# A change to a kernel

A Trainium2 kernel in Tile for eight cores. Each change is traced through the code before it is run; then its result is given, and at the end why.

## The inputs

From the reference program:

~~~python
D_MODEL = 1024
BATCH = 1
SEQ = 256
DEPTH = 2
HEAD_DIM = 64
ROPE_THETA = 10000.0
Q_BLOCK = 128
MLA_HEADS = 4
MLA_NOPE = 64
MLA_ROPE = 32
MLA_V = 64
MLA_Q_LORA = 256
MLA_KV_LORA = 128
MOBA_HEADS = 6
MOBA_BLOCK = 256
MOBA_TOPK = 3
MOBA_Q_CHUNK = 32
DIL_HEADS = 6
DIL_PAIRS = ((128, 1), (512, 4), (2048, 16))
MLA_W = MLA_HEADS * MLA_V
MOBA_W = MOBA_HEADS * HEAD_DIM
DIL_W = DIL_HEADS * HEAD_DIM
MIX_W = MLA_W + MOBA_W + DIL_W
SPLITS = (MLA_Q_LORA, MLA_KV_LORA, MLA_ROPE, 3 * MOBA_W, 3 * DIL_W)
N_IN = sum(SPLITS)
N_EXPERTS = 64
N_GROUPS = 8
EXP_PER_GROUP = N_EXPERTS // N_GROUPS
TOP_K = 2
D_EXPERT = 256
MOE_BLOCK = 128
ALPHA = (2 * DEPTH) ** 0.25
BETA = (8 * DEPTH) ** -0.25
LN_EPS = 1e-5
RMS_EPS = 1e-6
kernel_name = "hymba_mla_moba_dilated_grouped_moe"
_drawn_inputs = setup_float32
def setup_float32(seed: int = 0) -> dict:
    key = jax.random.key(0)
    ks = jax.random.split(key, 17)
    def nrm(k, shape, scale):
        return jax.random.normal(k, shape, jnp.float32) * scale
    x = nrm(ks[0], (BATCH, SEQ, D_MODEL), 1.0)
    col = jnp.concatenate([
        jnp.ones((MLA_Q_LORA + MLA_KV_LORA + MLA_ROPE + 2 * MOBA_W,), jnp.float32),
        jnp.full((MOBA_W,), BETA, jnp.float32),
        jnp.ones((2 * DIL_W,), jnp.float32),
        jnp.full((DIL_W,), BETA, jnp.float32)])
    w_in = nrm(ks[1], (DEPTH, D_MODEL, N_IN), D_MODEL ** -0.5) * col
    mla_q_norm = 1.0 + nrm(ks[2], (DEPTH, MLA_Q_LORA), 0.02)
    mla_w_uq = nrm(ks[3], (DEPTH, MLA_Q_LORA, MLA_HEADS * (MLA_NOPE + MLA_ROPE)), MLA_Q_LORA ** -0.5)
    mla_kv_norm = 1.0 + nrm(ks[4], (DEPTH, MLA_KV_LORA), 0.02)
    kv_col = jnp.tile(jnp.concatenate([jnp.ones((MLA_NOPE,), jnp.float32), jnp.full((MLA_V,), BETA, jnp.float32)]), MLA_HEADS)
    mla_w_ukv = nrm(ks[5], (DEPTH, MLA_KV_LORA, MLA_HEADS * (MLA_NOPE + MLA_V)), MLA_KV_LORA ** -0.5) * kv_col
    w_out = nrm(ks[6], (DEPTH, MIX_W, D_MODEL), MIX_W ** -0.5 * BETA)
    ln1_g = 1.0 + nrm(ks[7], (DEPTH, D_MODEL), 0.02)
    ln1_b = nrm(ks[8], (DEPTH, D_MODEL), 0.02)
    router_w = nrm(ks[9], (D_MODEL, N_EXPERTS), D_MODEL ** -0.5)
    router_b = nrm(ks[10], (N_EXPERTS,), 0.01)
    moe_w1 = nrm(ks[11], (DEPTH, N_EXPERTS, D_MODEL, D_EXPERT), D_MODEL ** -0.5)
    moe_w3 = nrm(ks[12], (DEPTH, N_EXPERTS, D_MODEL, D_EXPERT), D_MODEL ** -0.5)
    moe_w2 = nrm(ks[13], (DEPTH, N_EXPERTS, D_EXPERT, D_MODEL), D_EXPERT ** -0.5 * BETA)
    ln2_g = 1.0 + nrm(ks[14], (DEPTH, D_MODEL), 0.02)
    ln2_b = nrm(ks[15], (DEPTH, D_MODEL), 0.02)
    return {"x": x, "w_in": w_in, "mla_q_norm": mla_q_norm, "mla_w_uq": mla_w_uq,
            "mla_kv_norm": mla_kv_norm, "mla_w_ukv": mla_w_ukv, "w_out": w_out,
            "ln1_g": ln1_g, "ln1_b": ln1_b, "router_w": router_w, "router_b": router_b,
            "moe_w1": moe_w1, "moe_w3": moe_w3, "moe_w2": moe_w2,
            "ln2_g": ln2_g, "ln2_b": ln2_b}
def setup_float32(seed=0):
    import zlib
    import numpy as np
    out = dict(_drawn_inputs(seed))
    spreads = {}
    factors = {'mla_q_norm': 8.0, 'mla_kv_norm': 8.0}
    for name, (base, spread) in spreads.items():
        noise = np.random.default_rng([zlib.crc32(name.encode()), seed]).standard_normal(out[name].shape)
        drawn = base * np.exp(spread * noise) if base else spread * noise
        out[name] = __import__('jax').numpy.asarray(drawn.astype(out[name].dtype))
    for name, factor in factors.items():
        out[name] = (out[name] * factor).astype(out[name].dtype)
    return out
def setup_inputs():
    return {k: jnp.asarray(v).astype(jnp.bfloat16) for k, v in setup_float32(0).items()}
~~~

## The kernel

This version passes the check below. Parts that the changes do not touch are left out, as marked.

~~~python
import math
import ml_dtypes
import numpy as np
import concourse.bass as bass
import concourse.tile as tile
from concourse import mybir
BF = mybir.dt.bfloat16
F16 = mybir.dt.float16
F32 = mybir.dt.float32
U32 = mybir.dt.uint32
AF = mybir.ActivationFunctionType
OP = mybir.AluOpType
AX = mybir.AxisListType
ALPHA = 4 ** 0.25
NEG = -1e30
SLOTS = 64
WBUFS = 8
def input_shard_spec():
    c = ("core_a", "core_b", "hbm")
    return {
        "w_out": (None, c, None),
        "moe_w1": (None, c, None, None),
        "moe_w3": (None, c, None, None),
        "moe_w2": (None, c, None, None),
# ... lines 25 to 31 left out
    h = n // 2
    for j in range(h):
        m[j + h, j] = -1.0
        m[j, j + h] = 1.0
    return m
def _tables():
    eye = np.eye(128, dtype=np.float32)
    q = np.arange(256)[:, None]
    k = np.arange(256)[None, :]
    d = q - k
    causal = np.where(d >= 0, 0.0, NEG)
    cnt = ((d >= 0) & (d <= 128)).astype(int) + ((d >= 0) & (d % 4 == 0)) + ((d >= 0) & (d % 16 == 0))
    dil = np.where(cnt > 0, np.log(np.maximum(cnt, 1)) * 8.0, NEG)
    rot = np.zeros((128, 128), np.float32)
    rot[0:64, 0:64] = _rotm(64)
    rot[64:, 64:] = _rotm(64)
    per, sc = [], []
    for core in range(8):
        mla = core < 2
        bi = np.zeros((128, 128), np.float32) if mla else eye
        uk3 = np.zeros((128, 128), np.float32)
        if mla:
            for h in range(2):
                for i in range(32):
                    uk3[i, 64 * h + (i if i < 16 else i + 16)] = 1.0
        mk = causal if core < 5 else dil
        mask = np.concatenate([mk[0:128, 0:128], mk[128:256, 0:256]], axis=1).astype(np.float32)
        mhi = mask.astype(ml_dtypes.bfloat16).astype(np.float32)
        per.append(np.concatenate([bi, bi @ rot, uk3, uk3 @ rot, mhi, mask - mhi], axis=1))
        cs = np.zeros((2, 128, 256), np.float32)
        if mla:
            c, s = _rope(256, 32)
            for h in range(2):
                for half in range(2):
                    lo = 64 * h + 32 * half
                    cs[0, lo : lo + 16] = c.T
                    cs[1, lo : lo + 16] = s.T
        else:
            c, s = _rope(256, 64)
            cs[0] = np.concatenate([c.T] * 4)
            cs[1] = np.concatenate([s.T] * 4)
        a = np.zeros((128, 516), np.float32)
        a[:, 0] = 1.0 if mla else 0.0
        a[:, 1] = -0.5 if mla else 0.0
        a[:, 2] = 96 ** -0.5 if mla else 0.125
        a[:, 4:260] = cs[0]
        a[:, 260:516] = cs[1]
        sc.append(a)
    per = np.stack(per).astype(ml_dtypes.bfloat16)
    sc = np.stack(sc)
    triu = np.triu(np.ones((128, 128), np.float32), 1)
    sel = np.zeros((128, 2, 32), np.float32)
    selq = np.zeros((128, 128), np.float32)
    bones = np.zeros((128, 128), np.float32)
    for p in range(128):
        sel[p, 0, p % 16] = 1.0
        sel[p, 1, 16 + p % 16] = 1.0
        selq[(p // 16) % 4, p] = 1.0
        for r in range(128):
            if p // 64 == r // 64 and p % 16 == r % 16:
                bones[p, r] = 1.0 / 1024
    iota = np.tile(np.arange(64, dtype=np.float32), (128, 2))
    com = np.concatenate([eye, triu, selq, bones, iota, sel.reshape(128, 64)], axis=1).astype(ml_dtypes.bfloat16)
    return per, sc, com
def kernel(tc, ins, outs):
    nc = tc.nc
    out = outs[0]
    V, S, G, PE, SY = nc.vector, nc.scalar, nc.gpsimd, nc.tensor, nc.sync
    S.preload_act_table_set("natural_log_exp_and_others")
    per_np, sc_np, com_np = _tables()
    per_d = nc.inline_tensor(per_np)
    sc_d = nc.inline_tensor(sc_np)
    com_d = nc.inline_tensor(com_np)
    pid = SY.partition_id()
    nm = (pid + 6) // 8
    base = nm * 160 + nm * pid * 128 + 768 * ((pid + 3) // 8)
    stride_x = nm * 256
    with (
        tc.sbuf_pool(name="const", bufs=1) as cp,
        tc.sbuf_pool(name="work", bufs=1) as wp,
# ... lines 112 to 139 stand in the diff
        triu = com[:, 128:256]
        selq = com[:, 256:384]
        bonesb = com[:, 384:512]
        iota = com[:, 512:640]
# ... lines 144 to 213 stand in the diff
        oQ = [cp.tile([128, 1], F32 if l == 0 else BF, name=f"oQ{l}") for l in range(2)]
        for l in range(2):
            V.memset(oK[l][:], 1.0 / 128)
            V.memset(oQ[l][:], 1.0 / 256)
        pw = psum([128, 256])
        for _ in range(12):
            PE.matmul(pw[:], warm[:, 0:128], warm[:], start=True, stop=True)
        recvA = [[cp.tile([128, 1024], F32 if l == 0 else F16, name=f"recvA{l}{t}") for t in range(2)] for l in range(2)]
        recvB = cp.tile([128, 2, 1024], F16, name="recvB")
        recvG = [cp.tile([128, 2, 9], F16, name=f"recvG{l}") for l in range(2)]
        xT = cp.tile([128, 2048], F16, name="xT")
        xk = xT[:].rearrange("p (R k t a) -> p k t R a", R=8, k=8, t=2)
        xw = xT[:].rearrange("p (R k t a) -> p t k R a", R=8, k=8, t=2)
        for t in range(2):
            pt = psum([128, 8, 128], BF)
            for k in range(8):
                PE.transpose(pt[:, k], x_t[t][:, 128 * k : 128 * k + 128], ident)
# ... lines 231 to 236 stand in the diff
        identf = cp.tile([128, 128], F32, name="identf")
        G.tensor_copy(identf[:], ident)
        identf = identf[:]
        bonesf = cp.tile([128, 128], F32, name="bonesf")
        G.tensor_copy(bonesf[:], bonesb)
        bones = bonesf[:]
# ... lines 243 to 273 stand in the diff
            u["Nk"] = UNk[:].rearrange("p h i -> p (h i)")
            u["V"] = UV[:].rearrange("p h i -> p (h i)")
            us.append(u)
        lng = cp.tile([128, 8, 256], BF, name="lng")
# ... lines 278 to 287 stand in the diff
            PE.matmul(pt[:], ones[0:1, 0:32], rbr[:], start=True, stop=True)
            V.tensor_copy(rbf[:], pt[:])
            G.tensor_scalar(iota2[:], iota, -10000.0, None, OP.add)
        def flat(t):
            return t[:].rearrange("p t d -> p (t d)")
        nx = [0]
        def exchange(dst_t, dst, src_t, src, **kw):
            i = nx[0]
            nx[0] += 1
            rs, ls = tc.alloc_semaphore(f"xr{i}"), tc.alloc_semaphore(f"xl{i}")
            with tc.tile_critical(name=f"x{i}", done={(rs, 16): [dst_t], (ls, 16): [src_t]}):
                G.remote_dma_broadcast_einops(dst, src, remote_sem=rs, local_sem=ls, **kw)
        def layer_norm(recv, res, gi, l):
            hi = recv[0].dtype == F32
            sl = self32 if hi else sel
            pz = psum([128, 256])
            for j in range(4):
                for s in range(2):
                    qq = 2 * (j % 2) + s
# ... lines 307 to 323 stand in the diff
            xb = wp.tile([128, 256], BF if last else F16, name="xb", tag=f"xb{last}", bufs=2)
            xo = wp.tile([128, 256], F32, name="xo", tag="xo", bufs=2)
            outs_ = (xb,) if last else ((xo, xb) if gi == 0 else (xb, xo))
            for o in outs_:
                V.scalar_tensor_tensor(o[:], z[:], rs[:, 1:2], lng[:, 4 * gi + 2 + l], OP.mult, OP.add)
            return xo, xb
# ... lines 330 to 337 stand in the diff
                n = 32 if j == 3 else 128
# ... lines 339 to 344 stand in the diff
                Bh[j] = wp.tile([n, 256], F16, name=f"Bh{j}")
                if hi:
                    Bl[j] = wp.tile([n, 256], F16, name=f"Bl{j}")
                g = gg[0:n, j : j + 1]
                if j == 2:
                    pk = psum([128, 256])
                    PE.matmul(pk[:], oK[l][:], sq[2][:], start=True, stop=True)
                    SK = wp.tile([128, 256], F32, name="SK")
                    S.activation(SK[:], pk[:], AF.Ln, bias=eps[:, 0:1])
                    S.activation(SK[:], SK[:], AF.Exp, scale=expn)
                    if hi:
                        t2 = wp.tile([128, 256], F32, name="t2")
                        V.scalar_tensor_tensor(t2[:], pb[:], g, SK[:], OP.mult, OP.mult)
                        S.copy(Bh[2][:], t2[:])
                        V.tensor_tensor(Bl[2][:], t2[:], Bh[2][:], OP.subtract)
                    else:
                        V.scalar_tensor_tensor(Bh[2][:], pb[:], g, SK[:], OP.mult, OP.mult)
                elif hi:
                    S.activation(Bh[j][:], pb[:], AF.Copy, scale=g)
                    V.scalar_tensor_tensor(Bl[j][:], pb[:], g, Bh[j][:], OP.mult, OP.subtract)
                else:
                    V.tensor_scalar(Bh[j][:], pb[:], g, None, OP.mult)
            halves = (Bh, Bl) if hi else (Bh,)
            def acc(dst, terms):
                n = len(terms) * len(halves)
                i = 0
                for b in halves:
                    for lhs, j in terms:
                        PE.matmul(dst, lhs[0:32] if j == 3 else lhs, b[j][:], start=i == 0, stop=i == n - 1)
                        i += 1
            def rope(pr, nme):
                a = wp.tile([128, 512], F32, name="ra", tag="ra", bufs=2)
                c = wp.tile([128, 256], DT, name="rR", tag=f"{nme}R")
                V.tensor_tensor(a[:], pr[:].rearrange("p a b -> p (a b)"), cs, OP.mult)
                V.tensor_tensor(c[:], a[:, 0:256], a[:, 256:512], OP.add)
                return c
            pq = psum([128, 2, 256])
            acc(pq[:, 0], [(u["R"][0], 0), (u["R"][1], 1)])
            acc(pq[:, 1], [(u["Rr"][0], 0), (u["Rr"][1], 1)])
            qR = rope(pq, "q")
            pkk = psum([128, 2, 256])
            acc(pkk[:, 0], [(bI, 1), (uk3, 3)])
            acc(pkk[:, 1], [(bR, 1), (uk3r, 3)])
            kR = rope(pkk, "k")
            pn = psum([128, 2, 256])
            acc(pn[:, 0], [(u["N"][0], 0), (u["N"][1], 1)])
# ... lines 391 to 396 stand in the diff
                PE.matmul(pss[:, t : t + 1], sq[0][:, ts], oQ[l][:], start=True, stop=False)
                PE.matmul(pss[:, t : t + 1], sq[1][:, ts], oQ[l][:], start=False, stop=True)
            scq = wp.tile([128, 2], F32, name="scq")
# ... lines 400 to 471 stand in the diff
                PE.transpose(pt[:, c], x1[:, 128 * c : 128 * c + 128], identf)
            xr = wp.tile([128, 2, 4, 32], F32, name="xr")
            for c in range(2):
                o = xr[:, c].rearrange("p q (t a) -> p t q a", t=2)
                i = pt[:, c].rearrange("p (t q a) -> p t q a", t=2, q=4)
                if c:
                    V.tensor_copy(o, i)
                else:
                    S.copy(o, i)
            pl = psum([32, 64])
# ... lines 482 to 488 stand in the diff
            V.tensor_tensor(sb[:], s[:], rbf[:], OP.add)
            mx = wp.tile([32, 8, 8], F32, name="mx")
            for g in range(8):
                V.max(mx[:, g], sb[:, 8 * g : 8 * g + 8])
            gs = wp.tile([32, 8], F32, name="gs")
            V.tensor_tensor(gs[:], mx[:, :, 0], mx[:, :, 1], OP.add)
            gm = wp.tile([32, 4], F32, name="gm")
            V.tensor_reduce(gm[:, 0:1], gs[:], AX.X, OP.max)
            oh = wp.tile([32, 8], F32, name="ohg")
            V.tensor_scalar(oh[:], gs[:], gm[:, 0:1], None, OP.is_equal)
            t8 = wp.tile([32, 8], F32, name="t8")
            V.scalar_tensor_tensor(t8[:], oh[:], 1.0, mx[:, :, 1], OP.mult, OP.mult, accum_out=gm[:, 1:2])
            mk = wp.tile([32, 8, 8], F32, name="mk")
            V.scalar_tensor_tensor(mk[:].rearrange("p g e -> p (g e)"), sb[:], gm[:, 1:2], s[:], OP.is_ge, OP.mult)
            V.scalar_tensor_tensor(mk[:], mk[:], 1.0, oh[:].unsqueeze(2).broadcast_to([32, 8, 8]), OP.mult, OP.mult, accum_out=gm[:, 2:3])
            V.reciprocal(gm[:, 3:4], gm[:, 2:3])
            gt = wp.tile([32, 8, 9], F16, name="gt")
            V.tensor_copy(gt[:, :, 8], oh[:])
            V.tensor_scalar(gt[:, :, 0:8], mk[:], gm[:, 3:4], None, OP.mult)
            exchange(recvG[l], flat(recvG[l]), gt, gt[:].rearrange("p g e -> p (g e)"), rearrange="R (t a) (S e) -> S (R a) (t e)", sizes=dict(t=2, a=16, e=9))
        def moe(l):
            rg = recvG[l]
            m = rg[:, :, 8]
            pp1 = psum([128, 2])
            PE.matmul(pp1[:], triu, m, start=True, stop=True)
# ... lines 514 to 520 stand in the diff
                V.tensor_scalar(oh[:, t], iota2[:], pos[:, t : t + 1], None, OP.is_equal)
            px = psum([128, 8, SLOTS])
            for k in range(8):
                for t in range(2):
                    PE.matmul(px[:, k], recvB[:, t, 128 * k : 128 * k + 128], oh[:, t, 0:SLOTS], start=t == 0, stop=t == 1)
            xg = wp.tile([128, 8, SLOTS], F16, name="xg", tag="t2")
            S.copy(xg[:, 0:4], px[:, 0:4])
            V.tensor_copy(xg[:, 4:8], px[:, 4:8])
            y = big()
            def w13(pr):
                pa = psum([128, 2, 2, SLOTS])
                pb = psum([128, 2, 2, SLOTS])
                for which, pt in ((0, pa), (1, pb)):
                    for e2 in range(2):
                        wt = experts[l, 2 * pr + e2][which]
                        for mm in range(2):
                            for k in range(8):
                                PE.matmul(pt[:, e2, mm], wt[:, k, 128 * mm : 128 * mm + 128], xg[:, k], start=k == 0, stop=k == 7)
                sg = wp.tile([128, 2, 2, SLOTS], F32, name="sg", tag="sg", bufs=2)
                S.activation(sg[:], pa[:], AF.Exp, scale=-1.0)
                S.activation(sg[:], sg[:], AF.Ln, bias=eps[:, 2:3])
                S.activation(sg[:], sg[:], AF.Exp, scale=-1.0)
                return pa, pb, sg
            def act(pr, st):
                pa, pb, sg = st
                vb = wp.tile([128, 2, 2, SLOTS], F16, name="vb", tag="vb", bufs=2)
                V.tensor_tensor(vb[:], pb[:], Gt[:, 2 * pr : 2 * pr + 2].unsqueeze(2).broadcast_to([128, 2, 2, SLOTS]), OP.mult)
                ua = wp.tile([128, 2, 2, SLOTS], F16, name="ua", tag="ua", bufs=2)
                V.tensor_tensor(ua[:], sg[:], pa[:], OP.mult)
                hT = wp.tile([128, 2, 2, SLOTS], F16, name="hT", tag="hT", bufs=2)
                V.tensor_tensor(hT[:], ua[:], vb[:], OP.mult)
                return hT
            def w2(pr, hT):
                for hf in range(2):
                    for mm in range(2):
                        for e2 in range(2):
                            PE.matmul(
                                y[64 * e2 : 64 * e2 + 64, hf], hT[:, e2, mm], experts[l, 2 * pr + e2][2][:, mm, 512 * hf : 512 * hf + 512],
                                start=pr == 0 and mm == 0, stop=pr == 3 and mm == 1,
                            )
            st = w13(0)
            pG = psum([128, 8, SLOTS])
            for e in range(8):
                for t in range(2):
                    PE.matmul(pG[:, e], rg[:, t, e : e + 1].broadcast_to([128, 128]), oh[:, t, 0:SLOTS], start=t == 0, stop=t == 1)
            Gt = wp.tile([128, 8, SLOTS], F16, name="Gt", tag="SK")
            V.tensor_copy(Gt[:], pG[:])
            poh = psum([128, 2, 128], F16)
            for t in range(2):
                PE.transpose(poh[:, t], oh[:, t], ident16)
# ... lines 571 to 580 stand in the diff
            for t in range(2):
                part = wp.tile([128, 2048], F16, name="part", tag=f"part{t}")
                for hf in range(2):
                    pm = psum([128, 512])
                    PE.matmul(pm[:], ohT[:, t], yb[:, hf], start=True, stop=True)
                    if hf:
                        V.tensor_copy(part[:, 512:1024], pm[:])
                    else:
                        S.copy(part[:, 0:512], pm[:])
                exchange(recvA[1][t], recvA[1][t][:], part, part[:, 0:1024], rearrange="R (S a) f -> S (R a) f")
# ... lines 591 to 599 stand in the diff
                pt = psum([128, 2, 128], F16)
                for c in range(2):
                    PE.transpose(pt[:, c], x2b[:, 128 * c : 128 * c + 128], ident16)
                snd = wp.tile([128, 4, 2, 2, 16], F16, name="snd")
                for c in range(2):
                    o, i = snd[:, :, c].rearrange("p q t a -> p t q a"), pt[:, c].rearrange("p (t q a) -> p t q a", t=2, q=4)
                    if c:
                        S.copy(o, i)
# ... lines 608 to 613 stand in the diff
                exchange(recvO, recvO[:, 0:2048], x2b, x2b[:], repeat="R (g a) c -> S (R a) (g c)", sizes=dict(g=8, a=16))
                for t in range(2):
                    (SY if t else S).dma_start(out=out[0, 128 * t : 128 * t + 128, :], in_=recvO[:, 1024 * t : 1024 * t + 1024])
~~~

## The check

Each version is built for the chip and then run in the instruction-level simulator with its race detector on. The run must end, and the outputs must be finite and agree with the reference within bounds. A version can fail by a data race, a semaphore race, a deadlock, NaN or inf, wrong values, a read of memory that it has not written, or a refusal by the build. The simulator fills memory that was never written with NaN and refuses most reads of bytes that still belong to an earlier tile. Tile gives a tile its slot at its first write; tiles of one tag take their slots in the order in which the code first writes them, while other ready work may be reordered; a deadlock over slots is found when the kernel is built. The race detector takes semaphore waits and drains, with what follows from them, as order. Queue order serves between TensorE's matmuls and transposes, except in the row-tile case below; on another engine it does not order a compute instruction's write after an earlier compute instruction's read, whatever the distance. It also counts as data races, when nothing orders them, two engines on one PSUM bank and 32-partition quadrant, reads included; two matmuls from different row tiles of one tiling mode into one bank and quadrant; and two Pool instructions in which different Q7 cores both read or both write the same 16 partitions, the cores being counted from each operand's start partition. A wait on an engine's compute instruction covers its earlier compute instructions. Most reads of SBUF or PSUM bytes last written under another tensor's name are refused, padding included.

## Change 1, to the kernel above

~~~diff
--- before.py
+++ after.py
@@ -112,28 +112,44 @@
         tc.sbuf_pool(name="wexp", bufs=WBUFS) as wx,
         tc.psum_pool(name="ps", bufs=6) as pp,
         tc.psum_pool(name="psy", bufs=1) as py,
+        tc.manual_schedule(),
     ):
         def psum(shape, dt=F32):
             return pp.tile(shape, dt, name="ps", tag="ps")
         def big():
             return py.tile([128, 2, 512], F32, name="big", tag="big")
         w1s = [None, None]
-        def load_win(l, eng):
-            w = wp.tile([128, 8, 416], BF, name="w1in", tag="w1in")
+        def win_job(l, w, j, eng):
             src = ins["w_in"][l].rearrange("(k p) n -> p k n", p=128)
-            for j in (2, 0, 1):
-                eng.dma_start(out=w[:, :, 128 * j : 128 * j + 128], in_=src[:, :, bass.ds(base + 128 * j + stride_x * j, 128)])
-            eng.dma_start(out=w[:, :, 384:416], in_=src[:, :, 384:416])
-            w1s[l] = w
+            if j == 3:
+                return eng.dma_start(out=w[:, :, 384:416], in_=src[:, :, 384:416])
+            return eng.dma_start(out=w[:, :, 128 * j : 128 * j + 128], in_=src[:, :, bass.ds(base + 128 * j + stride_x * j, 128)])
         com = cp.tile([128, 704], BF, name="com")
         S.dma_start(out=com[:, 0:128], in_=com_d[:, 0:128])
         x_t = [wp.tile([128, 2048], BF, name="x_t", tag=f"part{t}") for t in range(2)]
         for t in range(2):
             S.dma_start(out=x_t[t][:, 0:1024], in_=ins["x"][0, 128 * t : 128 * t + 128, :])
-        load_win(0, SY)
-        S.dma_start(out=com[:, 128:704], in_=com_d[:, 128:704])
-        sc4 = cp.tile([128, 516], F32, name="sc4")
-        SY.dma_start(out=sc4[:], in_=sc_d[bass.ds(pid, 1)].rearrange("o p c -> (o p) c"))
+        w1s[0] = wp.tile([128, 8, 416], BF, name="w1in", tag="w1in")
+        win_job(0, w1s[0], 2, SY)
+        scl = cp.tile([128, 4], F32, name="scl")
+        SY.dma_start(out=scl[:], in_=sc_d[bass.ds(pid, 1), :, 0:4].rearrange("o p c -> (o p) c"))
+        gnr = wp.tile([6, 128], BF, name="gnr")
+        SY.dma_start(out=gnr[0:4], in_=ins["mla_q_norm"].rearrange("l (kt p) -> (l kt) p", p=128))
+        SY.dma_start(out=gnr[4:6], in_=ins["mla_kv_norm"][:, :])
+        win_job(0, w1s[0], 0, SY)
+        hp = pid % 2
+        raws = []
+        def load_u(l):
+            wuq = wp.tile([128, 2, 192], BF, name="wuq", tag=f"wuq{l}")
+            SY.dma_start(out=wuq[:], in_=ins["mla_w_uq"][l].rearrange("(kt p) n -> p kt n", p=128)[:, :, bass.ds(hp * 192, 192)])
+            wukv = wp.tile([128, 256], BF, name="wukv", tag=f"wukv{l}")
+            SY.dma_start(out=wukv[:], in_=ins["mla_w_ukv"][l][:, bass.ds(hp * 256, 256)])
+            raws.append((wuq, wukv))
+        load_u(0)
+        win_job(0, w1s[0], 1, SY)
+        win_job(0, w1s[0], 3, SY)
+        sc4 = cp.tile([128, 512], F32, name="sc4")
+        SY.dma_start(out=sc4[:], in_=sc_d[bass.ds(pid, 1), :, 4:516].rearrange("o p c -> (o p) c"))
         per = cp.tile([128, 1280], BF, name="per")
         SY.dma_start(out=per[:], in_=per_d[bass.ds(pid, 1)].rearrange("o p c -> (o p) c"))
         ident = com[:, 0:128]
@@ -144,70 +160,80 @@
         sel = com[:, 640:704].rearrange("p (s c) -> p s c", s=2)
         bI, bR, uk3, uk3r = (per[:, 128 * i : 128 * i + 128] for i in range(4))
         masks = [per[:, 512:896], per[:, 896:1280]]
-        alpha_c, expn, scale_c = sc4[:, 0:1], sc4[:, 1:2], sc4[:, 2:3]
-        cs = sc4[:, 4:516]
-        hp = pid % 2
-        raws = []
-        for l in range(2):
-            wuq = wp.tile([128, 2, 192], BF, name="wuq", tag=f"wuq{l}")
-            SY.dma_start(out=wuq[:], in_=ins["mla_w_uq"][l].rearrange("(kt p) n -> p kt n", p=128)[:, :, bass.ds(hp * 192, 192)])
-            wukv = wp.tile([128, 256], BF, name="wukv", tag=f"wukv{l}")
-            SY.dma_start(out=wukv[:], in_=ins["mla_w_ukv"][l][:, bass.ds(hp * 256, 256)])
-            gn = wp.tile([128, 3], BF, name=f"gn{l}")
-            S.dma_start(out=gn[:, 0:2], in_=ins["mla_q_norm"][l].rearrange("(kt p) -> p kt", p=128))
-            S.dma_start(out=gn[:, 2:3], in_=ins["mla_kv_norm"][l].rearrange("(p o) -> p o", o=1))
-            raws.append((wuq, wukv, gn))
+        alpha_c, expn, scale_c = scl[:, 0:1], scl[:, 1:2], scl[:, 2:3]
+        cs = sc4[:]
         wos = []
-        def load_wo(l):
+        def wo_job(l):
             w = wp.tile([128, 1024], BF, name="wo", tag="wo", bufs=2)
-            SY.dma_start(out=w[:], in_=ins["w_out"][l])
             wos.append(w)
-        load_wo(0)
+            return SY.dma_start(out=w[:], in_=ins["w_out"][l])
         xres0 = cp.tile([128, 256], BF, name="xres0")
-        xv = ins["x"][0].rearrange("(t R a) (q c) -> R t q a c", t=2, R=8, q=4)
-        for t in range(2):
-            for qq in range(4):
-                lo = 64 * t + 16 * qq
-                SY.dma_start(out=xres0[lo : lo + 16, :], in_=xv[bass.ds(pid, 1), t, qq].rearrange("o a c -> (o a) c"))
-        lnp = [wp.tile([4, 2, 2, 256], BF, name="lnp", tag=n) for n in ("P", "PT")]
-        for i, n in enumerate(("ln1_g", "ln1_b", "ln2_g", "ln2_b")):
-            S.dma_start(out=lnp[i // 2][:, i % 2], in_=ins[n].rearrange("l (q c) -> q l c", q=4))
+        lnp = wp.tile([4, 4, 2, 256], BF, name="lnp")
         rwb = wp.tile([128, 8, 64], BF, name="rwb")
-        S.dma_start(out=rwb[:], in_=ins["router_w"].rearrange("(k p) e -> p k e", p=128))
         rbr = wp.tile([1, 64], BF, name="rbr")
-        S.dma_start(out=rbr[:], in_=ins["router_b"].rearrange("(o e) -> o e", o=1))
+        def late_loads():
+            xv = ins["x"][0].rearrange("(t R a) (q c) -> R t q a c", t=2, R=8, q=4)
+            for t in range(2):
+                for qq in range(4):
+                    lo = 64 * t + 16 * qq
+                    SY.dma_start(out=xres0[lo : lo + 16, :], in_=xv[bass.ds(pid, 1), t, qq].rearrange("o a c -> (o a) c"))
+            for i, n in enumerate(("ln1_g", "ln1_b", "ln2_g", "ln2_b")):
+                SY.dma_start(out=lnp[:, i], in_=ins[n].rearrange("l (q c) -> q l c", q=4))
+            SY.dma_start(out=rwb[:], in_=ins["router_w"].rearrange("(k p) e -> p k e", p=128))
+            SY.dma_start(out=rbr[:], in_=ins["router_b"].rearrange("(o e) -> o e", o=1))
+            load_u(1)
         wdmas = []
         experts = {}
-        def throttled(ins_):
-            if len(wdmas) >= 3:
-                tc.add_manual_dep(
-                    ins_.ins, wdmas[-3].ins.name,
-                    mybir.DependencyInfo(mybir.DependencyClass.Sync, mybir.DependencyReason.DATA), reason="throttle",
-                )
-            wdmas.append(ins_)
-        def load_expert(l, e):
-            w = wx.tile([128, 6144], BF, name="wexp", tag="wexp")
-            w1 = w[:, 0:2048].rearrange("p (k f) -> p k f", k=8)
-            w3 = w[:, 2048:4096].rearrange("p (k f) -> p k f", k=8)
-            w2 = w[:, 4096:6144].rearrange("p (m f) -> p m f", m=2)
-            throttled(SY.dma_start(out=w1, in_=ins["moe_w1"][l, e].rearrange("(k p) f -> p k f", p=128)))
-            throttled(SY.dma_start(out=w3, in_=ins["moe_w3"][l, e].rearrange("(k p) f -> p k f", p=128)))
-            throttled(SY.dma_start(out=w2, in_=ins["moe_w2"][l, e].rearrange("(m p) f -> p m f", p=128)))
-            experts[l, e] = (w1, w3, w2)
-        for e in range(6):
-            load_expert(0, e)
-        load_win(1, SY)
-        load_wo(1)
-        for e in range(6, 8):
-            load_expert(0, e)
+        jobs = []
+        def expert_jobs(l, e):
+            def j0():
+                w = wx.tile([128, 6144], BF, name="wexp", tag="wexp")
+                w1 = w[:, 0:2048].rearrange("p (k f) -> p k f", k=8)
+                w3 = w[:, 2048:4096].rearrange("p (k f) -> p k f", k=8)
+                w2 = w[:, 4096:6144].rearrange("p (m f) -> p m f", m=2)
+                experts[l, e] = (w1, w3, w2)
+                return SY.dma_start(out=w1, in_=ins["moe_w1"][l, e].rearrange("(k p) f -> p k f", p=128))
+            jobs.append(j0)
+            jobs.append(lambda: SY.dma_start(out=experts[l, e][1], in_=ins["moe_w3"][l, e].rearrange("(k p) f -> p k f", p=128)))
+            jobs.append(lambda: SY.dma_start(out=experts[l, e][2], in_=ins["moe_w2"][l, e].rearrange("(m p) f -> p m f", p=128)))
         for e in range(8):
-            load_expert(1, e)
+            expert_jobs(0, e)
+        def win1():
+            w1s[1] = wp.tile([128, 8, 416], BF, name="w1in", tag="w1in")
+            return win_job(1, w1s[1], 2, SY)
+        jobs.append(win1)
+        for j in (0, 1, 3):
+            jobs.append(lambda j=j: win_job(1, w1s[1], j, SY))
+        jobs.append(lambda: wo_job(1))
+        for e in range(8):
+            expert_jobs(1, e)
+        def dep(a, b):
+            tc.add_manual_dep(
+                a.ins, b.ins.name,
+                mybir.DependencyInfo(mybir.DependencyClass.Sync, mybir.DependencyReason.DATA), reason="order",
+            )
+        def feed(n, after=None):
+            for _ in range(min(n, len(jobs))):
+                d = jobs.pop(0)()
+                if after is not None:
+                    dep(d, after)
+                    after = None
+                if len(wdmas) >= 3:
+                    dep(d, wdmas[-3])
+                wdmas.append(d)
+        wo_job(0)
+        feed(3)
+        late_loads()
+        feed(6)
         eps = cp.tile([128, 4], F32, name="eps")
         V.memset(eps[:, 0:1], 1e-6)
         V.memset(eps[:, 1:2], 1e-5)
         V.memset(eps[:, 2:3], 1.0)
         warm = cp.tile([128, 256], BF, name="warm")
         V.memset(warm[:], 0.0)
+        URs = [wp.tile([128, 4, 2, 32], BF, name=f"UR{l}") for l in range(2)]
+        for l in range(2):
+            G.memset(URs[l][:], 0.0)
         ones = cp.tile([128, 128], BF, name="ones")
         V.memset(ones[:], 1.0)
         oK = [cp.tile([128, 128], F32 if l == 0 else BF, name=f"oK{l}") for l in range(2)]
@@ -231,6 +257,7 @@
             pv = pt[:].rearrange("p k (R a) -> p k R a", a=16)
             V.tensor_copy(xw[:, t, 0:4], pv[:, 0:4])
             S.copy(xw[:, t, 4:8], pv[:, 4:8])
+        S.dma_start(out=com[:, 128:704], in_=com_d[:, 128:704])
         ident16 = cp.tile([128, 128], F16, name="ident16")
         G.tensor_copy(ident16[:], ident)
         ident16 = ident16[:]
@@ -243,31 +270,32 @@
         self32 = cp.tile([128, 2, 32], F32, name="self32")
         G.tensor_copy(self32[:], sel)
         us = []
-        for l in range(2):
-            wuq, wukv, gn = raws[l]
-            E = V if l == 0 else G
+        gnT = cp.tile([128, 6], F32, name="gnT")
+        def build_u(l, E):
+            wuq, wukv = raws[l]
             gg = wp.tile([128, 4], F32, name=f"gg{l}")
             E.memset(gg[:, 3:4], 1.0)
-            V.tensor_scalar(gg[:, 0:3], gn[:], -1.0, alpha_c, OP.add, OP.mult)
-            V.tensor_scalar(gg[:, 0:3], gg[:, 0:3], 1.0, None, OP.add)
+            E.tensor_scalar(gg[:, 0:2], gnT[:, 2 * l : 2 * l + 2], -1.0, alpha_c, OP.add, OP.mult)
+            E.tensor_scalar(gg[:, 2:3], gnT[:, 4 + l : 5 + l], -1.0, alpha_c, OP.add, OP.mult)
+            E.tensor_scalar(gg[:, 0:3], gg[:, 0:3], 1.0, None, OP.add)
             wv = wuq[:].rearrange("p kt (h j) -> p (kt h) j", h=2)
             wk = wukv[:].rearrange("p (h j) -> p h j", h=2)
             bIv = bI.rearrange("p (h j) -> p h j", h=2)
             u = {"g": gg}
-            UR = wp.tile([128, 4, 2, 32], BF, name=f"UR{l}")
+            UR = URs[l]
             URr = wp.tile([128, 4, 2, 32], BF, name=f"URr{l}")
             UN = wp.tile([128, 4, 64], BF, name=f"UN{l}")
             UNk = wp.tile([128, 2, 64], BF, name=f"UNk{l}")
             UV = wp.tile([128, 2, 64], BF, name=f"UV{l}")
-            G.memset(UR[:], 0.0)
-            V.tensor_scalar(UR[:, :, :, 0:16], wv[:, :, 64:96].rearrange("p g (s i) -> p g s i", s=2), alpha_c, None, OP.mult)
+            E.tensor_scalar(UR[:, :, :, 0:16], wv[:, :, 64:96].rearrange("p g (s i) -> p g s i", s=2), alpha_c, None, OP.mult)
+            E.tensor_scalar(UN[:], wv[:, :, 0:64], alpha_c, None, OP.mult)
+            E.tensor_scalar(UNk[:], wk[:, :, 0:64], alpha_c, None, OP.mult)
             UR0 = UR[:, 0:2].rearrange("p h s i -> p (h s i)")
-            V.tensor_tensor(UR0, UR0, bI, OP.add)
+            E.tensor_tensor(UR0, UR0, bI, OP.add)
             E.tensor_scalar(URr[:, :, 0], UR[:, :, 1], -1.0, None, OP.mult)
             E.tensor_copy(URr[:, :, 1], UR[:, :, 0])
-            V.tensor_scalar(UN[:], wv[:, :, 0:64], alpha_c, None, OP.mult)
-            V.tensor_scalar(UNk[:], wk[:, :, 0:64], alpha_c, None, OP.mult)
-            V.scalar_tensor_tensor(UV[:], wk[:, :, 64:128], alpha_c, bIv, OP.mult, OP.add)
+            E.tensor_scalar(UV[:], wk[:, :, 64:128], alpha_c, None, OP.mult)
+            E.tensor_tensor(UV[:], UV[:], bIv, OP.add)
             for n, tl in (("R", UR), ("Rr", URr)):
                 u[n] = [tl[:, 2 * kt : 2 * kt + 2].rearrange("p h s i -> p (h s i)") for kt in range(2)]
             u["N"] = [UN[:, 2 * kt : 2 * kt + 2].rearrange("p h i -> p (h i)") for kt in range(2)]
@@ -278,10 +306,11 @@
         rwf = cp.tile([128, 8, 64], F32, name="rwf")
         rbf = cp.tile([32, 64], F32, name="rbf")
         iota2 = cp.tile([128, 128], F32, name="iota2")
+        zev = {}
         def late_tables():
             for i in range(4):
                 pt = psum([128, 2, 256])
-                PE.matmul(pt[:], selq[0:4, :], lnp[i // 2][:, i % 2], start=True, stop=True)
+                PE.matmul(pt[:], selq[0:4, :], lnp[:, i], start=True, stop=True)
                 S.copy(lng[:, 2 * i : 2 * i + 2], pt[:])
             G.tensor_copy(rwf[:], rwb[:])
             pt = psum([32, 64])
@@ -307,17 +336,16 @@
                     PE.matmul(pz[32 * j : 32 * j + 32, :], sl[:, s], recv[j // 2][:, 256 * qq : 256 * qq + 256], start=s == 0, stop=s == 1)
             z = wp.tile([128, 256], F32, name="z", tag="sq0")
             st = wp.tile([128, 2], F32, name="st")
-            V.scalar_tensor_tensor(z[:], res[:], ALPHA, pz[:], OP.mult, OP.add, accum_out=st[:, 0:1])
+            zev[gi, l] = V.scalar_tensor_tensor(z[:], res[:], ALPHA, pz[:], OP.mult, OP.add, accum_out=st[:, 0:1])
             zz = wp.tile([128, 256], BF, name="zz")
             S.activation(zz[:], z[:], AF.Square, accum_out=st[:, 1:2])
             pm = psum([128, 2])
             PE.matmul(pm[:], bones, st[:], start=True, stop=True)
             mv = wp.tile([128, 4], F32, name="mv")
             V.tensor_copy(mv[:, 0:2], pm[:])
-            V.tensor_scalar(mv[:, 2:3], mv[:, 0:1], mv[:, 0:1], -1.0, OP.mult, OP.mult)
-            V.tensor_scalar(mv[:, 3:4], mv[:, 2:3], 1e-5, None, OP.add)
+            V.tensor_scalar(mv[:, 2:3], mv[:, 0:1], mv[:, 0:1], -1e-5, OP.mult, OP.add)
             rs = wp.tile([128, 2], F32, name="rs")
-            S.activation(rs[:, 0:1], mv[:, 1:2], AF.Ln, bias=mv[:, 3:4])
+            S.activation(rs[:, 0:1], mv[:, 2:3], AF.Ln, bias=mv[:, 1:2], scale=-1.0)
             S.activation(rs[:, 1:2], rs[:, 0:1], AF.Exp, scale=-0.5)
             V.scalar_tensor_tensor(z[:], z[:], mv[:, 0:1], lng[:, 4 * gi + l], OP.subtract, OP.mult)
             last = gi == 1 and l == 1
@@ -330,8 +358,10 @@
         def mixer(l):
             hi = l == 0
             DT = F32 if hi else F16
-            w, u, wo = w1s[l], us[l], wos[l]
-            gg = u["g"]
+            w, wo = w1s[l], wos[l]
+            if l:
+                u = us[l]
+                gg = u["g"]
             SQ = F32 if hi else BF
             Bh, Bl, sq = {}, {}, {}
             for j in (2, 0, 1, 3):
@@ -339,6 +369,15 @@
                 pb = psum([n, 256])
                 for k in range(8):
                     PE.matmul(pb[:], w[:, k, 128 * j : 128 * j + n], xk[:, k], start=k == 0, stop=k == 7)
+                if l and j == 2:
+                    feed(8, S.activation(wp.tile([128, 4], F32, name="dm")[:], pb[:, 0:4], AF.Square))
+                if hi and j == 2:
+                    pg = psum([128, 6], BF)
+                    PE.transpose(pg[:], gnr[:], ident[0:6, 0:6])
+                    V.tensor_copy(gnT[:], pg[:])
+                    build_u(0, V)
+                    u = us[0]
+                    gg = u["g"]
                 if j < 3:
                     sq[j] = wp.tile([128, 256], SQ, name="sq", tag=f"sq{j}")
                     S.activation(sq[j][:], pb[:], AF.Square)
@@ -391,6 +430,12 @@
             acc(pn[:, 1], [(u["Nk"], 2)])
             nN = wp.tile([128, 2, 256], DT, name="nN", tag="nN")
             S.copy(nN[:], pn[:])
+            pv = psum([128, 2, 128])
+            for t in range(2):
+                for i, b in enumerate(halves):
+                    PE.matmul(pv[:, t], b[2][:, 128 * t : 128 * t + 128], u["V"], start=i == 0, stop=i == len(halves) - 1)
+            vt = wp.tile([128, 2, 128], DT, name="vt", tag="vt")
+            S.copy(vt[:], pv[:])
             pss = psum([128, 2])
             for t in range(2):
                 ts = slice(128 * t, 128 * t + 128)
@@ -400,72 +445,80 @@
             S.activation(scq[:], pss[:], AF.Ln, bias=eps[:, 0:1])
             S.activation(scq[:], scq[:], AF.Exp, scale=expn)
             V.tensor_scalar(scq[:], scq[:], scale_c, None, OP.mult)
-            if l == 0:
-                late_tables()
-            pS = big()
+            pS1 = big()
+            pS0 = [psum([128, 128]) for _ in range(2)]
+            pSs = {(t, h): (pS1[:, h, 0:256] if t else pS0[h][:]) for t in range(2) for h in range(2)}
             off = (0, 128)
-            for t in range(2):
-                nk = 128 * (t + 1)
+            for t in (1, 0):
                 for h in range(2):
                     for i in range(2):
-                        PE.matmul(pS[:, h, off[t] : off[t] + nk], ident, masks[i][:, off[t] : off[t] + nk], start=i == 0, stop=False)
+                        PE.matmul(pSs[t, h], ident, masks[i][:, off[t] : off[t] + 128 * (t + 1)], start=i == 0, stop=False)
+            for t in (1, 0):
+                nk = 128 * (t + 1)
                 for qq, kk, i in ((nN[:, 0], nN[:, 1], 0), (qR, kR, 1)):
                     for h in range(2):
                         hs = slice(64 * h, 64 * h + 64)
-                        PE.matmul(pS[:, h, off[t] : off[t] + nk], qq[hs, 128 * t : 128 * t + 128], kk[hs, 0:nk], start=False, stop=i == 1)
-            pv = psum([128, 2, 128])
-            for t in range(2):
-                for i, b in enumerate(halves):
-                    PE.matmul(pv[:, t], b[2][:, 128 * t : 128 * t + 128], u["V"], start=i == 0, stop=i == len(halves) - 1)
-            vt = wp.tile([128, 2, 128], DT, name="vt", tag="vt")
+                        PE.matmul(pSs[t, h], qq[hs, 128 * t : 128 * t + 128], kk[hs, 0:nk], start=False, stop=i == 1)
             nmx = wp.tile([128, 2, 2], F32, name="nmx")
             lsum = wp.tile([128, 2, 2], F32, name="lsum")
             rl = wp.tile([128, 2, 2], F32, name="rl")
-            P = wp.tile([128, 2, 384], DT, name="P", tag="P")
-            for t in range(2):
+            P = {}
+            for t in (1, 0):
                 nk = 128 * (t + 1)
-                V.tensor_reduce(nmx[:, t], pS[:, :, off[t] : off[t] + nk], AX.X, OP.max, negate=True)
+                if t:
+                    V.tensor_reduce(nmx[:, 1], pS1[:, :, 0:256], AX.X, OP.max, negate=True)
+                else:
+                    for h in range(2):
+                        V.tensor_reduce(nmx[:, 0, h : h + 1], pS0[h][:], AX.X, OP.max, negate=True)
                 V.tensor_scalar(nmx[:, t], nmx[:, t], scq[:, t : t + 1], None, OP.mult)
                 for h in range(2):
-                    S.activation(P[:, h, off[t] : off[t] + nk], pS[:, h, off[t] : off[t] + nk], AF.Exp, bias=nmx[:, t, h : h + 1], scale=scq[:, t : t + 1], accum_out=lsum[:, t, h : h + 1])
-            V.tensor_copy(vt[:], pv[:])
+                    P[t, h] = wp.tile([128, nk], DT, name="P", tag=f"P{t}{h}")
+                    S.activation(P[t, h][:], pSs[t, h], AF.Exp, bias=nmx[:, t, h : h + 1], scale=scq[:, t : t + 1], accum_out=lsum[:, t, h : h + 1])
             idt = identf if hi else ident16
-            PT = wp.tile([128, 3, 2, 128], DT, name="PT", tag="PT")
-            os_ = {}
-            parts = []
-            for t in range(2):
-                nb = t + 1
-                b0 = t
+            PT, po, pO, oT = {}, {}, {}, {}
+            def trans(t):
+                for h in range(2):
+                    pT = psum([128, t + 1, 128], DT)
+                    for i in range(t + 1):
+                        PE.transpose(pT[:, i], P[t, h][:, 128 * i : 128 * i + 128], idt)
+                    PT[t, h] = wp.tile([128, t + 1, 128], DT, name="PT", tag=f"PT{t}{h}")
+                    (S.copy if h and not t else V.tensor_copy)(PT[t, h][:], pT[:])
+            def pvmul(t):
+                po[t] = psum([128, 2, 64])
+                for h in range(2):
+                    for i in range(t + 1):
+                        PE.matmul(po[t][:, h], PT[t, h][:, i], vt[:, i, 64 * h : 64 * h + 64], start=i == 0, stop=i == t)
                 V.reciprocal(rl[:, t], lsum[:, t])
-                pT = [psum([128, 2, 128], DT) for _ in range(nb)]
-                for i in range(nb):
-                    for h in range(2):
-                        PE.transpose(pT[i][:, h], P[:, h, 128 * (b0 + i) : 128 * (b0 + i) + 128], idt)
-                    (S.copy if i else V.tensor_copy)(PT[:, b0 + i], pT[i][:])
-                po = psum([128, 2, 64])
-                for h in range(2):
-                    for i in range(nb):
-                        PE.matmul(po[:, h], PT[:, b0 + i, h], vt[:, i, 64 * h : 64 * h + 64], start=i == 0, stop=i == nb - 1)
                 oS = wp.tile([128, 2, 64], DT, name="oS", tag="oS", bufs=2)
-                V.tensor_tensor(oS[:], po[:], rl[:, t].unsqueeze(2).broadcast_to([128, 2, 64]), OP.mult)
+                V.tensor_tensor(oS[:], po[t][:], rl[:, t].unsqueeze(2).broadcast_to([128, 2, 64]), OP.mult)
+                po[t] = oS
+            def otr(t):
                 pO = psum([128, 128], DT)
-                PE.transpose(pO[:], oS[:].rearrange("p h d -> p (h d)"), idt)
-                oT = wp.tile([128, 2, 128], F16, name="oT", tag="oT", bufs=2)
-                S.copy(oT[:, 0], pO[:])
-                ng = 1
+                PE.transpose(pO[:], po[t][:].rearrange("p h d -> p (h d)"), idt)
+                oT[t] = wp.tile([128, 2, 128], F16, name="oT", tag="oT", bufs=2)
+                S.copy(oT[t][:, 0], pO[:])
                 if hi:
-                    V.tensor_tensor(oT[:, 1], pO[:], oT[:, 0], OP.subtract)
-                    ng = 2
+                    V.tensor_tensor(oT[t][:, 1], pO[:], oT[t][:, 0], OP.subtract)
+            def outp(t):
+                ng = 2 if hi else 1
                 part = wp.tile([128, 1024 if hi else 2048], DT, name="part", tag=f"part{t}")
                 for hf in range(2):
                     pm = psum([128, 512])
                     for i in range(ng):
-                        PE.matmul(pm[:], oT[:, i], wo[:, 512 * hf : 512 * hf + 512], start=i == 0, stop=i == ng - 1)
+                        PE.matmul(pm[:], oT[t][:, i], wo[:, 512 * hf : 512 * hf + 512], start=i == 0, stop=i == ng - 1)
                     if hf:
                         V.tensor_copy(part[:, 512:1024], pm[:])
                     else:
                         S.copy(part[:, 0:512], pm[:])
                 exchange(recvA[l][t], recvA[l][t][:], part, part[:, 0:1024], rearrange="R (S a) f -> S (R a) f")
+            trans(1)
+            pvmul(1)
+            trans(0)
+            otr(1)
+            pvmul(0)
+            outp(1)
+            otr(0)
+            outp(0)
         def router(l, x1):
             pt = psum([128, 2, 128])
             for c in range(2):
@@ -482,7 +535,7 @@
             for i in range(8):
                 PE.matmul(pl[:], xr[:, i % 2, i // 2], rwf[:, i], start=i == 0, stop=i == 7)
             s = wp.tile([32, 64], F32, name="s")
-            S.activation(s[:], pl[:], AF.Exp, scale=-1.0)
+            zev["r", l] = S.activation(s[:], pl[:], AF.Exp, scale=-1.0)
             V.tensor_scalar(s[:], s[:], 1.0, None, OP.add)
             V.reciprocal(s[:], s[:])
             sb = wp.tile([32, 64], F32, name="sbr")
@@ -514,7 +567,8 @@
             pp2 = psum([128, 2])
             PE.matmul(pp2[:], ones[:], m, start=True, stop=True)
             pos = wp.tile([128, 2], F32, name="pos")
-            V.scalar_tensor_tensor(pos[:], m, -10000.0, pp1[:], OP.mult, OP.add)
+            zev["p", l] = V.scalar_tensor_tensor(pos[:], m, -10000.0, pp1[:], OP.mult, OP.add)
+            feed((11, 99)[l], zev["p", l])
             V.tensor_tensor(pos[:, 1:2], pos[:, 1:2], pp2[:, 0:1], OP.add)
             oh = wp.tile([128, 2, 128], F16, name="oh")
             for t in range(2):
@@ -571,10 +625,12 @@
             ohT = wp.tile([128, 2, 128], F16, name="ohT")
             S.copy(ohT[:], poh[:])
             for pr in range(4):
+                nst = w13(pr + 1) if pr < 3 else None
                 h_ = act(pr, st)
-                if pr < 3:
-                    st = w13(pr + 1)
                 w2(pr, h_)
+                st = nst
+                if l == 0 and pr < 3:
+                    feed((2, 3, 0)[pr])
             yb = wp.tile([128, 2, 512], F16, name="yb", tag="ra", bufs=2)
             S.copy(yb[:, 0], y[:, 0])
             V.tensor_copy(yb[:, 1], y[:, 1])
@@ -591,9 +647,14 @@
         res = xres0
         for l in range(2):
             mixer(l)
+            if l == 0:
+                build_u(1, G)
+                late_tables()
             x1, x1b = layer_norm(recvA[l], res, 0, l)
             exchange(recvB, flat(recvB), x1b, x1b[:], repeat="R (g a) c -> S (R a) (g c)", sizes=dict(g=8, a=16))
+            feed(2, zev[0, l])
             router(l, x1)
+            feed(2, zev["r", l])
             moe(l)
             x2, x2b = layer_norm(recvA[1], x1, 1, l)
             if l == 0:
@@ -608,6 +669,7 @@
                     else:
                         V.tensor_copy(o, i)
                 exchange(xT, xT[:], snd, snd[:].rearrange("p q c t a -> p (q c t a)"), repeat="R f x -> S f (R x)")
+                feed(2, zev[1, 0])
                 res = x2
             else:
                 recvO = wp.tile([128, 3328], BF, name="recvO", tag="w1in")
~~~

### Trace

1. The hunks, in order.
   - Setup: `tc.manual_schedule()` joins the `with`. `load_win` becomes `win_job`. `sc4` splits into `scl` [128,4] and `sc4` [128,512]. New `gnr` [6,128]. `lnp` is one [4,4,2,256] tile outside tags P/PT. Expert loads become a `jobs` list drained by `feed`. UR memsets move up.
   - The `com[:, 128:704]` load moves after the x transposes.
   - `build_u(l, E)` replaces the loop; `gnT` replaces `gn`.
   - `late_tables` reads `lnp[:, i]` and is called later.
   - `layer_norm`: variance algebra changes; `zev` is recorded.
   - `mixer`: gnr transpose into `pg`, `dm` read, early `pv`, scores in `pS1` (big) and two `pS0`, tags `P{t}{h}` and `PT{t}{h}`, new output order.
   - router/moe: feeds, and `w13(pr+1)` before `act(pr)`.
   - Main loop: `build_u(1, G)`, `late_tables`, feeds.

2. Is each weight job issued before its first use? Jobs 0–23 are layer 0 experts, 24–27 win1, 28 wo, 29–52 layer 1 experts.
   - `feed(3)` and `feed(6)` issue 0–8; `feed(2, zev[0, 0])` reaches 11 issued, `zev["r", 0]` 13, and `feed((11, 99)[l])` 24. All stand before `w13(0)`, so `experts[0, 7]` exists.
   - In the pair loop, 2 then 3 jobs issue 24–28, so `w1s[1]` and `wos[1]` exist before mixer(1).
   - After layer 0: 2 (31), 8 (39), 2 (41), 2 (43), then min(99, 10) gives 53, again before `w13(0)`.
   - Closures bind `l, e` through the function and `j=j`.

3. Can SY wait for ever? Job 29 is the ninth `wexp` tile and waits for expert (0,0), last read by `w2(0, h_)`. It is issued after moe(0) in program order. The last, job 50, waits for (0,7), read in pair 3. win1 waits for `w1s[0]`, last read at mixer(0) j=3. Each `after` is an earlier V or S instruction, and `wdmas[-3]` is an earlier DMA. `xres0`, `lnp`, `rwb` and `rbr` precede every feed that has an `after`. Every edge points backwards.

4. PSUM slots: `ps` has six banks, `big` two. Do in-order PE writes wait on a later reader?
   - mixer(0) writes pb2, pg, pk, pb0, pb1, pb3. The seventh, pq, needs a freed bank, at the latest that of pb2, whose last reader is `Bl[2]`; that needs pk, already issued.
   - Middle: pss, pS0[0], pS0[1], pT10, pT11, po1. Next pT00 takes pss's bank, read by the Ln; pT01 and pO take the pS0 banks, read by the Exps earlier in the code.
   - End: po0, two pm, pO, two pm follow their copies.
   - moe: pa0, pb0, pG, poh, pa1, pb1 fill six. pa2 is written after `act(0)` freed pa0; w13(3) follows `act(1)`. `sg` with bufs=2 has the same pattern: sg2 needs sg0, read in `act(0)`.
   
   No cycle forms.

5. Could score matmuls from different row tiles share a bank? `qq[hs...]` uses rows 0–63 for h=0 and 64–127 for h=1. `pS1[:, h, 0:256]` starts at byte 2048·h, a bank per head; `pS0[h]` is one bank each. So each bank holds one group with one `start`, and the zero region described in the Trainium skill's "PSUM — Partial Sum Buffer" catches no other group.
   V against S: `V.tensor_reduce` feeds nmx, which the Exp takes as bias. For t=0 both reduces precede `V.tensor_scalar(nmx[:, t]...)`, so no Exp reads pS0 beside a reduce. For pO, V subtracts `oT[t][:, 0]`, which S produced, so V follows S there.

6. Are the attention values kept? Mask columns 0:128 go to t=0 and 128:384 to t=1. `PT[t, h][:, i]` is keys by queries for block i, multiplied by `vt[:, i, ...]`. po is normalised by `rl[:, t]` into oS before `otr(t)`. vt is written from pv, which uses `b[2]` and `u["V"]`, both made. With `hi` false only `oT[:, 0]` is written and `ng` is 1. Sending t=1 first only changes which numbered semaphore serves which buffer, alike on every core.

7. gnr: rows 0–3 are (l,kt) and 4–5 kv; both DMAs fill all six. `PE.transpose(pg[:], gnr[:], ident[0:6, 0:6])` gives 128×6 in BF, six elements from a word boundary, an even run as the PSUM page wants. `gnT[:, 2l:2l+2]` and column `4+l` match. `com[:, 0:128]` was loaded first.

8. `build_u`: can G take it? Its operands are all SBUF, starting at partition 0, so no Q7 core touches another's partitions. Its forms are tensor_scalar, tensor_copy, tensor_tensor and memset; the three-operand UV line is split in two. The BF intermediate loses nothing: MLA cores have bI zero, others have alpha 0. UR is memset under its own name before the partial write. raws[1] comes from `load_u(1)`. `us` is appended in order 0, 1, before mixer(1). The Trainium skill does not say whether Pool takes a per-partition pointer scalar; that stays a small risk.

9. layer_norm: mv2 = mean² − 1e-5, then Ln(−mv2 + mv1) = Ln(E[z²] − mean² + 1e-5). That equals the old form. mv column 3 is unwritten and unread.

10. First writers. `com[:, 128:704]` is loaded before `bonesf`, `self32`, `selq` and `triu` are read. `late_tables` runs before layer_norm(0), so lng, rwf and rbf are ready. `scl` columns 0–2 hold alpha, expn and scale; `cs` is 512 wide, as `ra` needs. `dm` is written and never read.

11. Remote buffers: may a peer write early? recvB, recvG and recvA[1] of layer 1 follow mixer(1), which needs xT from every core, sent after that core's layer 0 reads. recvO shares the w1in slot, whose last reader precedes the layer 1 exchanges. The reordering moves no read past those sends.

12. Space, bytes per partition. wexp is 98,304. P was 3072 and is now 512+512+1024+1024 = 3072; PT likewise 3072. Added: lnp 4096, gnr 256, and some small tiles. Printed tiles come to about 206,000 against 208 KiB = 212,992 on the SBUF page. The room is above 5 KiB, though not large.

13. Forecast: no fault follows from the printed lines. The riskiest new access is the split scores with early `w13` under fixed order; `V.tensor_scalar(nmx[:, t]...)` closes the bank question, and `act(pr)` standing before the next `w13` closes the slot question. Residual risk is Pool's pointer scalars, and the space margin.

Verdict before the run: it passes the check (chance of passing: 80 in 100).

### Result

The version passed the check.

## Why change 1 passed

A near version read memory that it had not written, or went out of bounds:

~~~text
concourse.bass_interp.WorkerFailure: Worker process crashed during simulation: 1 (exit code 1), 2 (exit code 1), 3 (exit code 1), 4 (exit code 1), 5 (exit code 1), 6 (exit code 1), 7 (exit code 1), 8 (exit code 1)
Worker 1 raised RuntimeError: Attempt to read data for sbuf tensor wexp_1404 (id: 213) accessed memory that's potentially conflicting with
- wexp_633 (line 190, id: 121)
(The other workers' errors are in this exception's `raised`, and on stderr.)
~~~

From that version to this one:

~~~diff
--- before.py
+++ after.py
@@ -569,5 +569,5 @@
             pos = wp.tile([128, 2], F32, name="pos")
             zev["p", l] = V.scalar_tensor_tensor(pos[:], m, -10000.0, pp1[:], OP.mult, OP.add)
-            feed((11, 9)[l], zev["p", l])
+            feed((11, 99)[l], zev["p", l])
             V.tensor_tensor(pos[:, 1:2], pos[:, 1:2], pp2[:, 0:1], OP.add)
             oh = wp.tile([128, 2, 128], F16, name="oh")
~~~

The easiest place to break is the job list. `feed` issues a DMA only when called, so every slice of `experts` must be issued before `moe` reads it. The list holds 24 jobs for layer 0, 4 for the second `w1in`, 1 for `wo` and 24 for layer 1, 53 in all.

The start issues 3 + 6, layer 0 adds 2, 2 and 11 (24), and its pair loop adds 2 and 3 (29). `feed(2, zev[1, 0])` makes 31, `feed(8, ...)` in the mixer 39, and the two feeds of 2 make 43. Ten jobs remain, and `min(n, len(jobs))` lets 99 take exactly those ten, before `w13(0)`. The pair loop cannot add more, since its feed needs `l == 0`.

With 9 in place of 99, 52 jobs are issued. The missing one is the `moe_w2` load into `w[:, 4096:6144]` of expert (1, 7). Its tile already has a slot, because `j0` wrote its first third, but the last third still holds an earlier expert's bytes. The message says this: a read of `wexp_1404` conflicts with `wexp_633`. That the reader is `w2(3, ...)` and the earlier tile expert (0, 7) is likely; the message does not name them. The deciding rule, that the simulator refuses most reads of bytes that still belong to an earlier tile, comes from the check and the message.

The trace in hindsight. The forecast was right. Step 2 decided it: its counts 9, 11, 13, 24, 29, 31, 39, 41, 43 and 53 all recount correctly, and it names the `min(99, 10)` on which the near version turns.

Step 11 is false in one part: "recvB, recvG and recvA[1] of layer 1 follow mixer(1)". The first layer 1 send into `recvA[1]` stands inside mixer(1), in `outp`, as `exchange(recvA[l][t], ...)`. It still comes after that mixer's reads of `xT`, so the conclusion holds.

Step 4 is false in one part: the last reader of pb2 in mixer(0) is not `Bl[2]`, which reads only `t2` and `Bh[2]`. It is `V.scalar_tensor_tensor(t2[:], pb[:], g, SK[:], OP.mult, OP.mult)`. That line needs pk through `SK`, so the conclusion holds. Step 13's "`act(pr)` standing before the next `w13`" holds only for `w13(pr + 2)`; `w13(pr + 1)` stands before `act(pr)`, as step 1 says.

Step 12 gives "about 206,000" for the printed tiles without showing the sum, and some lines are left out, so the full total stayed open. The pass settles the space doubt and step 8's doubt about pointer scalars for the build and the simulator. A run on a chip: not run.

To carry over. When loads move from straight code into a queue drained by counted calls, add up the calls along the program and check that every slice, the last one included, is issued before its reader. A tile whose first part was loaded can still hold old bytes in the rest.
